# A change to a kernel

A Trainium2 kernel in raw Bass. Each change is traced through the code before it is run; then its result is given, and at the end why.

## The inputs

From the reference program:

~~~python
D_MODEL = 1024
BATCH = 1
SEQ = 1024
DEPTH = 1
DEC_BATCH = 1
DEC_SEQ = 32
PAST_LEN = 1024
CHUNK = 64
Q_BLOCK = 128
EPS = 1e-6
GLA_HEADS = 4
GLA_DK = 64
GLA_DV = 128
GLA_LOWRANK = 16
GLA_GATE_NORM = 16.0
FOX_HEADS = 8
FOX_HD = 64
FOX_SCALE = FOX_HD ** -0.5
MIX_WIDTH = GLA_HEADS * GLA_DV + FOX_HEADS * FOX_HD
IN_SIZES = (GLA_HEADS * GLA_DK, GLA_HEADS * GLA_DK, GLA_HEADS * GLA_DV, GLA_HEADS * GLA_DV,
            GLA_LOWRANK, FOX_HEADS * FOX_HD, FOX_HEADS * FOX_HD, FOX_HEADS * FOX_HD, FOX_HEADS)
IN_WIDTH = sum(IN_SIZES)
PEER_HEADS = 8
PEER_NKEYS = 128
PEER_NEXP = PEER_NKEYS * PEER_NKEYS
PEER_DKEY = 256
PEER_TOPK = 16
PEER_BLOCK = 512
kernel_name = 'hybrid_gla_fox_peer_stream_step'
_drawn_inputs = setup_inputs
def setup_inputs(seed: int = 0) -> dict:
    key = jax.random.key(seed)
    ks = jax.random.split(key, 20)
    f32 = jnp.float32
    def nrm(k, shape, scale):
        return scale * jax.random.normal(k, shape, f32)
    return dict(
        x_prompt=nrm(ks[0], (BATCH, SEQ, D_MODEL), 1.0),
        x_sample=nrm(ks[1], (DEC_BATCH, DEC_SEQ, D_MODEL), 1.0),
        cache_fox_k=nrm(ks[2], (DEPTH, DEC_BATCH, PAST_LEN, FOX_HEADS, FOX_HD), 1.0),
        cache_fox_v=nrm(ks[3], (DEPTH, DEC_BATCH, PAST_LEN, FOX_HEADS, FOX_HD), 1.0),
        cache_fox_logf=jax.nn.log_sigmoid(1.0 + jax.random.normal(ks[4], (DEPTH, DEC_BATCH, PAST_LEN, FOX_HEADS), f32)),
        state_gla=nrm(ks[5], (DEPTH, DEC_BATCH, GLA_HEADS, GLA_DK, GLA_DV), 0.5),
        g_norm1=1.0 + nrm(ks[6], (DEPTH, D_MODEL), 0.02),
        w_in=nrm(ks[7], (DEPTH, D_MODEL, IN_WIDTH), D_MODEL ** -0.5),
        w_gla_a2=nrm(ks[8], (DEPTH, GLA_LOWRANK, GLA_HEADS * GLA_DK), GLA_LOWRANK ** -0.5),
        b_gla_a=nrm(ks[9], (DEPTH, GLA_HEADS * GLA_DK), 0.1),
        g_gla_onorm=1.0 + nrm(ks[10], (DEPTH, GLA_DV), 0.02),
        g_fox_qnorm=1.0 + nrm(ks[11], (DEPTH, FOX_HD), 0.02),
        g_fox_knorm=1.0 + nrm(ks[12], (DEPTH, FOX_HD), 0.02),
        b_fox_f=1.0 + nrm(ks[13], (DEPTH, FOX_HEADS), 0.1),
        w_out=nrm(ks[14], (DEPTH, MIX_WIDTH, D_MODEL), MIX_WIDTH ** -0.5),
        g_norm2=1.0 + nrm(ks[15], (DEPTH, D_MODEL), 0.02),
        w_peer_q=nrm(ks[16], (DEPTH, D_MODEL, PEER_HEADS * PEER_DKEY), D_MODEL ** -0.5),
        peer_subkeys=nrm(ks[17], (DEPTH, PEER_HEADS, 2, PEER_NKEYS, PEER_DKEY // 2), (PEER_DKEY // 2) ** -0.5),
        peer_u=nrm(ks[18], (DEPTH, PEER_NEXP, D_MODEL), D_MODEL ** -0.5),
        peer_v=nrm(ks[19], (DEPTH, PEER_NEXP, D_MODEL), PEER_HEADS ** -0.5),
    )
def setup_inputs(seed=0):
    import zlib
    import numpy as np
    out = dict(_drawn_inputs(seed))
    spreads = {}
    factors = {'g_gla_onorm': 2.863, 'g_fox_qnorm': 4.296, 'g_fox_knorm': 3.125, 'g_norm2': 3.511}
    for name, (base, spread) in spreads.items():
        noise = np.random.default_rng([zlib.crc32(name.encode()), seed]).standard_normal(out[name].shape)
        drawn = base * np.exp(spread * noise) if base else spread * noise
        out[name] = __import__('jax').numpy.asarray(drawn.astype(out[name].dtype))
    for name, factor in factors.items():
        out[name] = (out[name] * factor).astype(out[name].dtype)
    return out
~~~

## The kernel

This version passes the check below. Parts that the changes do not touch are left out, as marked.

~~~python
from contextlib import ExitStack
import concourse.bass as bass
from concourse import mybir
F32 = mybir.dt.float32
BF16 = mybir.dt.bfloat16
U32 = mybir.dt.uint32
ALU = mybir.AluOpType
ACT = mybir.ActivationFunctionType
AX = mybir.AxisListType
P = 128
D = 1024
KD = D // P
T = 1024
TILES = T // P
ALL = TILES + 1
S_T = 32
COPIES = P // S_T
# ... lines 18 to 21 left out
FH, FD = 8, 64
# ... lines 23 to 32 left out
PH, NKEY, DKEY, TOPK = 8, 128, 128, 16
SLOTS = PH * TOPK
LEVELS = [64, 32, 16, 8, 4, 2, 1]
# ... lines 36 to 40 left out
def mix_phase(nc, ctx, io, dram, shared):
    def sb(n, s, d=F32):
        return ctx.enter_context(nc.sbuf_tensor(n, s, d))
# ... lines 44 to 47 left out
    ident = sb("ident", [P, P])
# ... lines 49 to 93 left out
    S = sb("gla_state", [GK, GH, GV])
# ... lines 95 to 109 left out
    O = ps("ps_o", [P, GH, GV])
# ... lines 111 to 116 left out
    def sem(n):
        return ctx.enter_context(nc.semaphore(n))
# ... lines 119 to 123 left out
    x_in = [sem(f"x_loaded{b}") for b in range(2)]
# ... lines 125 to 177 left out
    passed = sem("mix_waits_passed")
# ... lines 179 to 183 left out
    def last(sample):
        return S_T if sample else P
    def over_tiles(eng, tile, prompt_done=None):
# ... lines 187 to 196 left out
    def _(sp):
        for dst, src in ((g1[:], dram["g1"]), (ident[:], dram["ident"]),
                         (tri[:], dram["tri"]), (masks[:], dram["masks"]), (wa[:], io["w_gla_a2"][0]),
                         (ba[:], io["b_gla_a"]), (bf[:], io["b_fox_f"].to_broadcast([P, FH])),
                         (gon[:], io["g_gla_onorm"].to_broadcast([P, GV])),
                         (gqk[:, 0, :], io["g_fox_qnorm"].to_broadcast([P, FD])),
                         (gqk[:, 1, :], io["g_fox_knorm"].to_broadcast([P, FD])),
# ... lines 204 to 210 left out
    def _(pool):
        def load(t, b):
            pool.dma_start(xT[b][:].rearrange("p k t -> p (k t)"), dram["xT"][bass.ds(t, 1)].rearrange("o p n -> (o p) n")).then_inc(x_in[b], 16)
            pool.dma_start(xr[b][:], dram["xr"][bass.ds(t, 1)].rearrange("o p n -> (o p) n")).then_inc(x_in[b], 16)
        def stores(t, b, u, sample):
            out = "s" if sample else "p"
            rows = last(sample)
# ... lines 218 to 258 left out
    def _(act):
# ... lines 260 to 310 left out
    def _(pe):
# ... lines 312 to 394 left out
    def _(dve):
        def tile(t, b, u, sample):
# ... lines 397 to 418 left out
            for l in lv:
                half = LEVELS[l]
# ... lines 421 to 438 left out
            for n, l in enumerate(lv):
                half = LEVELS[l]
# ... lines 441 to 460 left out
            rows = fqk[b][:].rearrange("p c (h d) -> p (c h) d", d=FD)
            dve.tensor_tensor(rows, rows, frs[:].unsqueeze(2).to_broadcast([P, 2 * FH, FD]), ALU.mult).then_inc(f_n, 1)
            wait(dve, f_n, t + 1)
            for c in range(2):
                rows = fqk[b][:, c, :].rearrange("p (h d) -> p h d", d=FD)
                dve.tensor_tensor(rows, rows, gqk[:, c, :].unsqueeze(1).to_broadcast([P, FH, FD]), ALU.mult).then_inc(f_g, 1)
            wait(dve, ds_mm, t + 1)
            for h in range(GH):
                dve.scalar_tensor_tensor(out=S[:, h, :], in0=S[:, h, :], scalar=eb[:, h, n_last - 1:n_last], in1=ds_ps[:, h, :],
                                         op0=ALU.mult, op1=ALU.add).then_inc(s_up, 1)
            wait(dve, o_std, t + 1)
            dve.reciprocal(ors[:], ostd[:]).then_inc(o_rs, 1)
            wait(dve, o_rs, t + 1)
            wait(dve, sg, t + 1)
            for h in range(GH):
                dve.scalar_tensor_tensor(out=mixg[b][:, h * GV:(h + 1) * GV], in0=O[:, h, :], scalar=ors[:, h:h + 1],
                                         in1=zg[b][:, h * GV:(h + 1) * GV], op0=ALU.mult, op1=ALU.mult).then_inc(mixd, 1)
        def past():
# ... lines 479 to 483 left out
            dve.tensor_scalar(past_nc[:], C[0:PB * FH, 0:P], past_carry[:], -1.0, ALU.add, ALU.mult).then_inc(past_r, 1)
            dve.wait_ge(c_c, TILES + 1)
            dve.tensor_scalar(carry[:], C[0:FH, 256:257], -1.0, None, ALU.mult).then_inc(past_r, 1)
# ... lines 487 to 497 left out
        for k in range(KD):
            dve.wait_ge(w_ld[k], 16)
            dve.tensor_scalar(w[:, k, :], w[:, k, :], g1[:, k:k + 1], None, ALU.mult).then_inc(w_sc, 1)
        over_tiles(dve, tile, past)
def attend_phase(nc, ctx, io, dram):
    def sb(n, s, d=F32):
        return ctx.enter_context(nc.sbuf_tensor(n, s, d))
    def ps(n, s, d=F32):
        return ctx.enter_context(nc.psum_tensor(n, s, d))
    def sem(n):
        return ctx.enter_context(nc.semaphore(n))
    KA = FD + 1
    w = sb("w_out", [P, KD, D])
    ident = sb("ident_f", [P, P])
# ... lines 512 to 522 left out
    xm = [sb(f"x_mid{b}", [P, D]) for b in range(2)]
# ... lines 524 to 529 left out
    S = [ps("ps_scores0", [P, 1536]), ps("ps_scores1", [P, 1024])]
    Q = [ps(f"ps_quad{b}", [P, 4, P]) for b in range(2)]
    O = ps("ps_fox_o", [P, FH, FD])
# ... lines 533 to 540 left out
    s_mm = sem("scores_done")
    mx = sem("row_max_ready")
    nmx = sem("neg_max_ready")
    ex = sem("probs_ready")
    p_t = sem("prob_quads_transposed")
    p_ev = sem("prob_quads_ready")
# ... lines 547 to 554 left out
    passed = sem("attend_waits_passed")
    CR = 2
# ... lines 557 to 567 left out
    def _(sp):
        sp.dma_start(ident[:], dram["ident"]).then_inc(cst, 16)
# ... lines 570 to 572 left out
        sp.dma_start(v[:, 0:TILES, :], io["p_fox_v"].rearrange("(n p) c -> p n c", p=P)).then_inc(kv_in, 16)
        for t in range(ALL):
            sample = t == TILES
            rows = S_T if sample else P
# ... lines 577 to 581 left out
            if sample:
                sp.wait_ge(pv, quads_before(TILES) + CR)
# ... lines 584 to 587 left out
                sp.dma_start(kT[FD:KA, :, PAST:PAST + S_T], dram["negc"][:, T:T + S_T].rearrange("(o h) t -> o h t", o=1)).then_inc(kv_in, 16)
                sp.dma_start(v[:, 0:PB, :], io["cache_fox_v"].rearrange("(n p) c -> p n c", p=P)).then_inc(kv_in, 16)
                sp.dma_start(v[0:S_T, PB, :], io["s_fox_v"]).then_inc(kv_in, 16)
            k_src = io["s_fox_k"] if sample else io["p_fox_k"][t * P:(t + 1) * P, :]
            sp.dma_start(kr[0:rows, :], k_src).then_inc(t_in, 16)
# ... lines 593 to 597 left out
            if t:
                sp.dma_start(dram["xm"][t - 1], xm[(t - 1) % 2][:]).then_inc(xm_st, 16)
        sp.wait_ge(xm_r, 2 * ALL)
        sp.dma_start(dram["xm"][ALL - 1], xm[(ALL - 1) % 2][:]).then_inc(xm_st, 16)
        sp.wait_ge(xm_st, 16 * ALL)
    @block.gpsimd
    def _(pool):
        pool.sem_inc(q_cp, CR)
        pool.wait_ge(one, 1)
        for t in range(ALL):
            pool.wait_ge(kq_ev, 4 * (t + 1))
            with pool.Fori(0, FH // 2) as hp:
                for b in range(2):
                    g = FH * t + 2 * hp + b
                    pool.wait_ge(s_mm, g - 1 + CR)
                    pool.sem_inc(passed, 1)
                    pool.tensor_copy(qh[b][:], qT[:, bass.ds(2 * hp + b, 1), :].rearrange("k o t -> k (o t)")).then_inc(q_cp, 1)
    @block.scalar
    def _(act):
        act.sem_inc(ex, CR)
        for t in range(ALL):
            rows = S_T if t == TILES else P
            at = PAST if t == TILES else t * P
            for n in range(4):
                act.wait_ge(kq_t, 4 * t + n + 1)
                hs = slice(4 * (n % 2), 4 * (n % 2) + 4)
                if n < 2:
                    act.activation(kT[0:FD, hs, at:at + rows], Q[n % 2][0:FD, :, 0:rows], ACT.Copy).then_inc(kq_ev, 1)
                else:
                    act.wait_ge(q_cp, FH * t + CR)
                    act.activation(qT[0:FD, hs, :], Q[n % 2][0:FD], ACT.Copy, scale=FOX_SCALE).then_inc(kq_ev, 1)
            total = shape(t)[1]
            wait(act, o_n, t)
            with act.Fori(0, FH // 2) as hp:
                for b in range(2):
                    g = FH * t + 2 * hp + b
                    act.wait_ge(nmx, g + 1)
                    act.wait_ge(p_t, quads_before(t) + (2 * hp + b - 1) * quads(t) + CR)
                    act.sem_inc(passed, 1)
                    src = S[0 if t == TILES else b]
                    act.activation(pr[b][:, 0:total], src[:, 0:total], ACT.Exp, bias=nm[b][:],
                                   accum_out=l[:, bass.ds(2 * hp + b, 1)]).then_inc(ex, 1)
            for n in range(2):
                act.wait_ge(mx_t, 2 * t + n + 1)
                wait(act, y_mm, 2 * t)
                act.activation(mixT[:, 4 * n:4 * n + 4, :], Q[n][:], ACT.Copy).then_inc(mx_ev, 1)
    @block.tensor
    def _(pe):
        pe.sem_inc(s_mm, CR)
# ... lines 647 to 649 left out
        for t in range(ALL):
            sample = t == TILES
            rows = S_T if sample else P
# ... lines 653 to 656 left out
            pe.wait_ge(p_ev, q0 + CR)
            wait(pe, mx_ev, 2 * t)
            for n in range(4):
                if n >= 2:
                    pe.wait_ge(kq_ev, 4 * t + n - 1)
                src, r = (kr, rows) if n < 2 else (qr, P)
                for h in range(4):
                    c = (4 * (n % 2) + h) * FD
                    tr = pe.transpose(Q[n % 2][0:FD, h, 0:r], src[0:r, c:c + FD], ident[0:r, 0:r])
# ... lines 666 to 670 left out
            def scores(h, g, b):
                pe.wait_ge(q_cp, g + 1 + CR)
                dst = S[0 if sample else b]
                pe.wait_ge(ex, g - (0 if sample else 1) + CR)
                pe.sem_inc(passed, 1)
                for lo, hi in chunks:
                    own = hi == total
                    mm = pe.matmul(dst[:, lo:hi], qh[b][:], kT[:, bass.ds(h, 1), lo:hi].rearrange("k o t -> k (o t)"), start=True, stop=not own)
                wd = blocks[-1]
                mm = pe.matmul(dst[:, total - wd:total], identb[:], causal[:, 1 if sample else 0, 0:wd], start=False, stop=True)
                mm.then_inc(s_mm, 1)
            def values(h, g, b, qh0):
                pe.wait_ge(ex, g + 1 + CR)
                pe.sem_inc(passed, 1)
                def turn(q):
                    e = (b * nq + q) % 2
                    pe.wait_ge(p_ev, q0 + qh0 + q - 1 + CR)
                    pe.sem_inc(passed, 1)
                    for n in range(4 * q, min(4 * q + 4, len(blocks))):
                        tr = pe.transpose(Q[e][0:blocks[n], n - 4 * q, :], pr[b][:, n * P:n * P + blocks[n]], ident[:])
                    tr.then_inc(p_t, 1)
                def use(q):
                    e = (b * nq + q) % 2
                    pe.wait_ge(p_ev, q0 + qh0 + q + 1 + CR)
                    pe.sem_inc(passed, 1)
                    for n in range(4 * q, min(4 * q + 4, len(blocks))):
                        mm = pe.matmul(O[:, bass.ds(h, 1), :].rearrange("p o d -> p (o d)"), pT[e][0:blocks[n], n - 4 * q, :],
                                       v[0:blocks[n], n, bass.ts(h, FD)], start=(n == 0), stop=(n == len(blocks) - 1))
                    mm.then_inc(pv, 1)
# ... lines 700 to 705 left out
            with pe.Fori(0, FH // 2) as hp:
# ... lines 707 to 711 left out
            pe.wait_ge(p_ev, quads_before(t + 1) + CR)
            for n in range(2):
                for k in range(4):
                    tr = pe.transpose(Q[n][:, k, :], mix[:, (4 * n + k) * P:(4 * n + k + 1) * P], ident[:])
# ... lines 716 to 718 left out
            pe.wait_ge(ex, FH * (t + 1) + CR)
            for n in range(2):
                for k in range(KD):
                    mm = pe.matmul(S[1][:, n * 512:(n + 1) * 512], mixT[:, k, :], w[:, k, n * 512:(n + 1) * 512], start=(k == 0), stop=(k == KD - 1))
                mm.then_inc(y_mm, 1)
    @block.vector
    def _(dve):
        dve.memset(qT[FD:KA, :, :], 1.0).then_inc(one, 1)
        dve.sem_inc(p_ev, CR)
        for t in range(ALL):
# ... lines 729 to 731 left out
            with dve.Fori(0, FH // 2) as hp:
                for b in range(2):
                    g = FH * t + 2 * hp + b
                    dve.wait_ge(s_mm, g + 1 + CR)
                    dve.tensor_reduce(m[b][:], S[0 if t == TILES else b][:, 0:total], AX.X, ALU.max).then_inc(mx, 1)
                    dve.wait_ge(mx, g + 1)
                    dve.wait_ge(ex, g - 1 + CR)
                    dve.tensor_scalar(nm[b][:], m[b][:], -1.0, None, ALU.mult).then_inc(nmx, 1)
                    for q in range(nq):
# ... lines 741 to 745 left out
                        if full:
                            dve.tensor_copy(pT[e][:, 0:len(full), :], Q[e][:, 0:len(full), :]).then_inc(p_ev, 1)
                        else:
                            dve.tensor_copy(pT[e][0:S_T, 0, :], Q[e][0:S_T, 0, :]).then_inc(p_ev, 1)
            dve.wait_ge(ex, FH * (t + 1) + CR)
            dve.reciprocal(rl[:], l[:]).then_inc(rls, 1)
# ... lines 752 to 754 left out
            dve.tensor_tensor(mix[:, GH * GV:].rearrange("p (h d) -> p h d", d=FD), O[:],
                              rl[:].unsqueeze(2).to_broadcast([P, FH, FD]), ALU.mult).then_inc(o_n, 1)
            for n in range(2):
                dve.wait_ge(y_mm, 2 * t + n + 1 if n else 2 * t + 2)
                wait(dve, xm_st, 16 * (t - 1))
                dve.tensor_tensor(xm[t % 2][:, n * 512:(n + 1) * 512], S[1][:, n * 512:(n + 1) * 512], xr[:, n * 512:(n + 1) * 512], ALU.add).then_inc(xm_r, 1)
def peer_phase(nc, ctx, io, dram):
    def sb(n, s, d=F32):
        return ctx.enter_context(nc.sbuf_tensor(n, s, d))
    def ps(n, s, d=F32):
        return ctx.enter_context(nc.psum_tensor(n, s, d))
    def sem(n):
        return ctx.enter_context(nc.semaphore(n))
    RING = 8
    STEP = 2 * RING
    GRP = 4
    K2 = TOPK * TOPK
    w = sb("w_peer_q", [P, KD, PH * 2 * DKEY])
    sub = sb("subkeys_T", [P, PH * 2, NKEY])
    g2 = sb("g_norm2_rows", [P, D])
    ident = sb("ident_p", [P, P])
    fold = sb("fold_copies", [P, P])
    iota = sb("iota16", [P, TOPK])
    eps = sb("eps_peer", [P, 1])
    xm = [sb(f"x_mid_in{b}", [P, D]) for b in range(2)]
    h2 = [sb(f"h2_rows{b}", [P, D]) for b in range(2)]
    h2T = sb("h2_T", [P, KD, P])
    hss = sb("h2_sumsq", [P, 1])
    hstd = sb("h2_std", [P, 1])
    hrs = sb("h2_rstd", [P, 1])
    qr = sb("peer_q_rows", [P, 2 * DKEY])
    qT = sb("peer_q_T", [P, 2, P])
    s1 = sb("key_scores", [P, 2, NKEY])
    s2 = sb("key_scores_rest", [P, 2, NKEY])
    kv = sb("key_top", [P, 2, TOPK])
    ki = sb("key_top_index", [P, 2, TOPK], U32)
    kf = sb("key_top_index_f", [P, 2, TOPK])
    cand = sb("candidates", [P, TOPK, TOPK])
    cand2 = sb("candidates_rest", [P, TOPK, TOPK])
# ... lines 794 to 800 stand in the diff
    pe_ = sb("top_exp", [P, TOPK])
    psum_ = sb("top_exp_sum", [P, 1])
    pinv = sb("top_exp_sum_inv", [P, 1])
    idx = [sb(f"expert_index{b}", [P, SLOTS], U32) for b in range(2)]
    gw = [sb(f"expert_weight{b}", [P, SLOTS]) for b in range(2)]
    idx_s = sb("sample_index", [P, SLOTS // COPIES], U32)
    gw_s = sb("sample_weight", [P, SLOTS // COPIES])
    ixs = sb("staged_index", [P, 2, RING], U32)
    ring = sb("uv_ring", [P, RING, 2 * D])
    dots = sb("u_dot_h", [P, 2, GRP])
# ... lines 811 to 816 stand in the diff
    QR = ps("ps_q_rows", [P, 512])
    SC = ps("ps_key_scores", [P, 512])
    cst = sem("peer_consts_loaded")
    wld = sem("peer_weights_loaded")
    init = sem("peer_inited")
    x_in = [sem(f"x_mid_loaded{b}") for b in range(2)]
    p_sq = sem("h2_squared")
    p_std = sem("h2_std_ready")
    p_rs = sem("h2_rstd_ready")
    p_h2 = sem("h2_ready")
    p_t = sem("h2_transposed")
    p_ev = sem("h2_T_ready")
    q_mm = sem("peer_q_done")
    q_ev = sem("peer_q_rows_ready")
    qt_t = sem("peer_q_transposed")
    qt_ev = sem("peer_q_T_ready")
    s_mm = sem("key_scores_done")
    s_ev = sem("key_scores_ready")
    chain = sem("routing_steps")
    ex = sem("top_exp_ready")
    nmr = sem("neg_top_ready")
    routed = sem("head_routed")
    spread = sem("sample_slots_spread")
    staged = sem("index_staged")
    slot = [sem(f"uv_landed{r}") for r in range(RING)]
    dotted = sem("u_dotted")
    geld = sem("gelu_ready")
    cfd = sem("coefficients_ready")
    dgd = sem("diagonal_ready")
    summed = sem("v_summed")
# ... lines 847 to 872 stand in the diff
                         (g2[:], io["g_norm2"].to_broadcast([P, D])), (sub[:], dram["subkeys_T"])):
            sp.dma_start(dst, src).then_inc(cst, 16)
# ... lines 875 to 923 stand in the diff
                act.activation(qr[:], QR[:, 0:2 * DKEY], ACT.Copy).then_inc(q_ev, 1)
            if part == 1:
                act.wait_ge(qt_t, n + 1 + CR)
                act.wait_ge(s_mm, n + CR)
                act.activation(qT[:], TB[0][:, 0:2, :], ACT.Copy).then_inc(qt_ev, 1)
            if part == 2:
                act.wait_ge(s_mm, n + 1 + CR)
                act.wait_ge(routed, n + CR)
                act.activation(s1[:], SC[:, 0:2 * NKEY].rearrange("p (c k) -> p c k", c=2), ACT.Copy).then_inc(s_ev, 1)
# ... lines 933 to 981 stand in the diff
            pe.sem_inc(passed, 1)
            for n in range(2):
# ... lines 984 to 993 stand in the diff
                mm.then_inc(q_mm, 1)
            if part == 1:
                pe.wait_ge(q_ev, n + 1 + CR)
                pe.wait_ge(qt_ev, n + CR)
                pe.sem_inc(passed, 1)
                for c in range(2):
                    tr = pe.transpose(TB[0][:, c, :], qr[:, c * DKEY:(c + 1) * DKEY], ident[:])
                tr.then_inc(qt_t, 1)
            if part == 2:
                pe.wait_ge(qt_ev, n + 1 + CR)
                pe.wait_ge(s_ev, n + CR)
                pe.sem_inc(passed, 1)
                for c in range(2):
# ... lines 1007 to 1047 stand in the diff
                dve.sem_inc(passed, 1)
            def did(ins):
                done[0] += 1
                ins.then_inc(chain, 1)
            def top16(values, rest, v, i, count):
                for c in range(count):
                    did(dve.max(out=v(c)[:, 0:8], in_=values(c)))
                ready()
                for c in range(count):
                    did(dve.max_index(out=i(c)[:, 0:8], in_max=v(c)[:, 0:8], in_values=values(c)))
                    did(dve.match_replace(out=rest(c), in_to_replace=v(c)[:, 0:8], in_values=values(c), imm_value=NEG_FILL))
                ready()
                for c in range(count):
                    did(dve.max(out=v(c)[:, 8:16], in_=rest(c)))
# ... lines 1062 to 1136 stand in the diff
    with ExitStack() as ctx:
        attend_phase(nc, ctx, io, dram)
    with ExitStack() as ctx:
        peer_phase(nc, ctx, io, dram)
_WEIGHTS = ["g_norm1", "w_in", "w_gla_a2", "b_gla_a", "g_gla_onorm", "g_fox_qnorm", "g_fox_knorm", "b_fox_f",
            "w_out", "g_norm2", "w_peer_q"]
def kernel(**inputs):
    import numpy as np
    import concourse.bacc as bacc
    from concourse.bass_utils import run_bass_kernel_spmd
    nc = bacc.Bacc("TRN2", target_bir_lowering=False, num_devices=1)
    arrays = {}
    def inp(name, a):
        a = np.ascontiguousarray(a)
        arrays["in_" + name] = a
        return nc.dram_tensor("in_" + name, a.shape, mybir.dt.from_np(a.dtype), kind="ExternalInput").ap()
    def out(name, shape):
        return nc.dram_tensor("out_" + name, shape, F32, kind="ExternalOutput").ap()
    x = {k: np.asarray(v) for k, v in inputs.items()}
    io = {name: inp(name, x[name]) for name in _WEIGHTS}
    io["cache_fox_logf"] = inp("cache_fox_logf", x["cache_fox_logf"])
    io["state_gla"] = inp("state_gla", x["state_gla"][0, 0])
    for s, n in (("p", T), ("s", S_T)):
        io[s + "_fox_k"] = out(s + "_fox_k", (n, FH * FD))
        io[s + "_fox_v"] = out(s + "_fox_v", (n, FH * FD))
        io[s + "_fox_logf"] = out(s + "_fox_logf", (n, FH))
        io[s + "_state"] = out(s + "_state", (GH, GK, GV))
        io["y_" + s] = out("y_" + s, (n, D))
    rows = np.concatenate([x["x_prompt"][0]] + [x["x_sample"][0]] * COPIES).reshape(ALL, P, D)
    dram = {
        "xr": inp("x_rows", rows),
        "xT": inp("x_T", rows.reshape(ALL, P, KD, P).transpose(0, 3, 2, 1).reshape(ALL, P, D)),
    }
    dram["uv"] = inp("peer_uv", np.concatenate([x["peer_u"][0], x["peer_v"][0]], axis=1))
    dram["subkeys_T"] = inp("subkeys_T", x["peer_subkeys"][0].transpose(3, 0, 1, 2).reshape(P, PH * 2, NKEY))
    dram["iota"] = inp("iota16", np.tile(np.arange(TOPK, dtype=np.float32), (P, 1)))
    dram["fold"] = inp("fold_copies", (np.arange(P)[:, None] % S_T == np.arange(P)[None, :] % S_T).astype(np.float32))
    dram["g1"] = inp("g_norm1_T", x["g_norm1"].reshape(KD, P).T)
    s, t = np.arange(P)[:, None], np.arange(P)[None, :]
    tri = np.stack([s <= t, (s <= t) & (s // S_T == t // S_T)], axis=1)
    level = [(s // (2 * h) == t // (2 * h)) & (s % (2 * h) < h) & (t % (2 * h) >= h) for h in LEVELS] + [s == t]
    n, m = np.arange(PB * FH)[:, None], np.arange(PB * FH)[None, :]
    before = (n % FH == m % FH) & (n // FH < m // FH)
    dram["ident"] = inp("ident", np.eye(P, dtype=np.float32))
    dram["tri"] = inp("tri", tri.astype(np.float32))
    dram["masks"] = inp("level_masks", np.stack(level, axis=1).astype(np.uint32))
    dram["earlier"] = inp("earlier_blocks", np.concatenate([before, n % FH == np.arange(FH)[None, :]], axis=1).astype(np.float32))
    import ml_dtypes
    dram["ident_b"] = inp("ident_bf16", np.eye(P, dtype=ml_dtypes.bfloat16))
    dram["causal"] = inp("causal_neg", (np.stack([t > s, t > s % S_T], axis=1) * NEG).astype(ml_dtypes.bfloat16))
    dram["kT_past"] = inp("past_k_T", x["cache_fox_k"][0, 0].transpose(2, 1, 0))
    io["cache_fox_v"] = inp("cache_fox_v", x["cache_fox_v"].reshape(PAST, FH * FD))
    for name, shape in (("xm", (ALL, P, D)), ("q", (ALL, P, FH * FD)), ("mixg", (ALL, P, GH * GV)), ("negc", (FH, ALL * P)), ("negc_past", (PB * FH, P))):
        dram[name] = nc.dram_tensor("scratch_" + name, shape, F32).ap()
# ... lines 1191 to 1194 left out
    return (got("y_p", 1, T, D), got("y_s", 1, S_T, D),
            got("p_fox_k", 1, 1, T, FH, FD), got("p_fox_v", 1, 1, T, FH, FD), got("p_fox_logf", 1, 1, T, FH),
            got("p_state", 1, 1, GH, GK, GV),
            got("s_fox_k", 1, 1, S_T, FH, FD), got("s_fox_v", 1, 1, S_T, FH, FD), got("s_fox_logf", 1, 1, S_T, FH),
            got("s_state", 1, 1, GH, GK, GV))
~~~

## The check

Each version is built for the chip and then run in the instruction-level simulator with its race detector on. The run must end, and the outputs must be finite and agree with the reference within bounds. A version can fail by a data race, a semaphore race, a deadlock, NaN or inf, wrong values, a read of memory that it has not written, or a refusal by the build. The simulator fills memory that was never written with NaN and refuses most reads of bytes that still belong to an earlier tile.

## Change 1, to the kernel above

~~~diff
--- before.py
+++ after.py
@@ -794,7 +794,6 @@
     tv = sb("expert_top", [P, TOPK])
     ti = sb("expert_top_index", [P, TOPK], U32)
     ab = sb("expert_pair", [P, 2, TOPK], U32)
-    abf = sb("expert_pair_f", [P, 2, TOPK])
     hot = sb("expert_pair_one_hot", [P, 2, TOPK, TOPK])
     pick = sb("expert_pair_keys", [P, 2, TOPK])
     nmx = sb("neg_top", [P, 1])
@@ -811,6 +810,7 @@
     gel = sb("gelu_u_dot_h", [P, 2, GRP])
     coef = sb("coefficients", [P, 2, GRP])
     diag = sb("coef_diag", [P, RING, P])
+    sums = [sb(f"v_sums{b}", [P, D]) for b in range(2)]
     res = sb("y_rows", [P, D])
     acc = [ps(f"ps_acc{b}", [P, 2, 512]) for b in range(2)]
     TB = [ps(f"ps_turn{b}", [P, 4, P]) for b in range(2)]
@@ -847,26 +847,50 @@
     a_in = sem("acc_started")
     a_ev = sem("y_rows_ready")
     y_st = sem("y_landed")
+    added = sem("v_added")
+    cleared = sem("sums_cleared")
+    r_free = sem("y_rows_free")
+    spread_w = sem("sample_weights_spread")
     passed = sem("peer_waits_passed")
     CR = 2
     block = ctx.enter_context(nc.Block())
-    def pipeline(eng, pre, step, last, finish):
-        pre(0, 0, 1)
-        with eng.Fori(0, PH) as j:
-            step(None, 0, 0, 0, j)
+    def pipeline(eng, pre, open_, step, finish):
+        pre(0, 0)
+        step(None, 0, 0, (0, 0, 0))
         with eng.Fori(0, TILES // 2) as i:
             for b in range(2):
                 t = 2 * i + b
-                pre(t + 1, 1 - b, i + 1 + b)
-                with eng.Fori(0, PH) as j:
-                    step(t, b, t + 1, 1 - b, j)
+                open_(t, b, i + 1 + b)
+                with eng.Fori(0, PH - 1) as j:
+                    step(t, b, j, (t, b, j + 1))
+                pre(t + 1, 1 - b)
+                step(t, b, PH - 1, (t + 1, 1 - b, 0))
                 finish(t, b)
-        last()
-        with eng.Fori(0, PH // COPIES) as j:
-            step(TILES, 0, None, 0, j)
+        open_(TILES, 0, None)
+        for j in range(PH):
+            step(TILES, 0, j, (TILES, 0, j + 1) if j + 1 < PH else None)
         finish(TILES, 0)
     def nothing(*_):
         pass
+    PT = RING - 2
+    DONE = PT * (SLOTS // RING) * TILES
+    ADDED = 2 * (SLOTS // RING) * TILES
+    def place(r):
+        return r - r // GRP
+    def summed_of(t, j, c, r):
+        return PT * ((SLOTS // RING) * t + 2 * j + c) + place(r) + 1
+    def added_of(t, j, c, r):
+        return 2 * ((SLOTS // RING) * t + 2 * j + c - 1) + r // GRP + 1 + CR
+    def free_of_sample(eng, j, n):
+        r = GRP * (j % 2) + n
+        if j >= 2:
+            eng.wait_ge(summed, DONE + PT + GRP * (j - 2) + n + 1)
+        elif n < GRP - 1:
+            eng.wait_ge(summed, DONE + place(r) + 1)
+        else:
+            eng.wait_ge(added, ADDED - 2 + r // GRP + 1 + CR)
+    def group(t, j, q=0):
+        return (SLOTS // GRP) * t + (j if t is TILES else (STEP // GRP) * j + q)
     @block.sync
     def _(sp):
         for dst, src in ((ident[:], dram["ident"]), (fold[:], dram["fold"]), (iota[:], dram["iota"]),
@@ -875,49 +899,65 @@
         sp.dma_start(w[:], io["w_peer_q"][0].rearrange("(k p) n -> p k n", p=P)).then_inc(wld, 16)
     @block.gpsimd
     def _(pool):
-        def step(t, b, rt, rb, j):
+        def gather(r, index):
+            pool.indirect_dma_start(out=ring[:, r, :], out_offset=None, in_=dram["uv"],
+                                    in_offset=bass.IndirectOffsetOnAxis(ap=index, axis=0)).then_inc(slot[r], 16)
+        def load(t, b):
+            pool.dma_start(xm[b][:], dram["xm"][bass.ds(t, 1)].rearrange("o p n -> (o p) n")).then_inc(x_in[b], 16)
+        def open_(t, b, u):
+            if t is TILES:
+                return
+            pool.wait_ge(a_in, t + CR)
+            pool.wait_ge(p_h2, t + 1)
+            pool.sem_inc(passed, 1)
+            load(t + 1, 1 - b)
+        def step(t, b, j, route):
             if t is None:
                 return
-            base = SLOTS * t + STEP * j
-            src = idx_s if rt is None else idx[b]
+            if t is TILES:
+                pool.wait_ge(spread, COPIES * (j + 1))
+                for n in range(GRP):
+                    free_of_sample(pool, j, n)
+                    gather(GRP * (j % 2) + n, idx_s[:, GRP * j + n:GRP * j + n + 1])
+                return
             for c in range(2):
-                pool.wait_ge(summed, base + RING * c + 1)
-                if rt is None:
-                    pool.wait_ge(spread, 2 * COPIES)
-                else:
-                    pool.wait_ge(routed, PH * (t + 1) + CR)
+                pool.wait_ge(summed, summed_of(t, j, c, 0))
+                pool.wait_ge(added, added_of(t, j, c, 0) - 1)
+                pool.wait_ge(routed, PH * t + j + 1 + CR)
                 pool.sem_inc(passed, 1)
-                pool.tensor_copy(ixs[:, c, :], src[:, bass.ds(STEP * j + RING * c, RING)]).then_inc(staged, 1)
+                pool.tensor_copy(ixs[:, c, :], idx[b][:, bass.ds(STEP * j + RING * c, RING)]).then_inc(staged, 1)
                 pool.wait_ge(staged, 2 * PH * t + 2 * j + c + 1)
                 for r in range(RING):
-                    pool.wait_ge(summed, base + RING * c + r + 1)
+                    if r % GRP < GRP - 1:
+                        pool.wait_ge(summed, summed_of(t, j, c, r))
+                    else:
+                        pool.wait_ge(added, added_of(t, j, c, r))
                     pool.sem_inc(passed, 1)
-                    pool.indirect_dma_start(out=ring[:, r, :], out_offset=None, in_=dram["uv"],
-                                            in_offset=bass.IndirectOffsetOnAxis(ap=ixs[:, c, r:r + 1], axis=0)).then_inc(slot[r], 16)
+                    gather(r, ixs[:, c, r:r + 1])
+        load(0, 0)
         pool.wait_ge(init, 2)
-        pipeline(pool, nothing, step, nothing, nothing)
+        pipeline(pool, nothing, open_, step, nothing)
     @block.scalar
     def _(act):
-        act.sem_inc(q_ev, CR)
-        act.sem_inc(qt_ev, CR)
-        act.sem_inc(s_ev, CR)
-        act.sem_inc(p_ev, CR)
-        act.sem_inc(geld, CR)
+        for given, n in ((q_ev, CR), (qt_ev, CR), (s_ev, CR), (p_ev, CR), (geld, CR), (dgd, PT), (r_free, 1)):
+            act.sem_inc(given, n)
         act.wait_ge(cst, 80)
         act.wait_ge(init, 2)
-        def pre(t, b, u):
-            act.wait_ge(a_in, t - 1 + CR)
-            act.dma_start(xm[b][:], dram["xm"][bass.ds(t, 1)].rearrange("o p n -> (o p) n")).then_inc(x_in[b], 16)
-            act.wait_ge(dotted, SLOTS * (t - 1) + SLOTS + 1)
+        def squares(t, b, u):
             act.wait_ge(x_in[b], 16 * u)
+            act.wait_ge(dotted, SLOTS * (t - 1) + 1 if not isinstance(t, int) or t else 1)
             act.activation(h2[b][:], xm[b][:], ACT.Square, accum_out=hss[:]).then_inc(p_sq, 1)
             act.wait_ge(p_sq, t + 1)
             act.activation(hstd[:], hss[:], ACT.Sqrt, bias=eps[:], scale=1.0 / D).then_inc(p_std, 1)
+        def open_(t, b, u):
+            if t is not TILES:
+                squares(t + 1, 1 - b, u)
+        def pre(t, b):
             act.wait_ge(q_mm, PH * t + CR)
             for n in range(2):
                 act.wait_ge(p_t, 2 * t + n + 1)
                 act.activation(h2T[:, 4 * n:4 * n + 4, :], TB[n][:], ACT.Copy).then_inc(p_ev, 1)
-        def route(n, part):
+        def route_part(n, part):
             if part == 0:
                 act.wait_ge(q_mm, n + 1 + CR)
                 act.wait_ge(qt_t, n + CR)
@@ -933,49 +973,59 @@
             if part == 3:
                 act.wait_ge(nmr, n + 1)
                 act.activation(pe_[:], tv[:], ACT.Exp, bias=nmx[:], accum_out=psum_[:]).then_inc(ex, 1)
-        def step(t, b, rt, rb, j):
-            for q in range(STEP // GRP):
-                if rt is not None:
-                    if q < 3:
-                        route(PH * rt + j, q)
-                if t is not None:
-                    slots(t, j, q, fold if rt is None else ident)
-            if rt is not None:
-                route(PH * rt + j, 3)
-        def slots(t, j, q, matrix):
-            base = SLOTS * t + STEP * j + GRP * q
-            g = (SLOTS // GRP) * t + (STEP // GRP) * j + q
-            act.wait_ge(dotted, base + GRP + 1 + SLOTS)
+        def slots(t, j, q):
+            g = group(t, j, q)
+            act.wait_ge(dotted, GRP * (g + 1) + 1)
             act.wait_ge(cfd, g - 1 + CR)
             act.activation(gel[:, q % 2, :], dots[:, q % 2, :], ACT.Gelu).then_inc(geld, 1)
             act.wait_ge(cfd, g + 1 + CR)
-            for n in range(GRP):
+            for n in range(GRP if t is TILES else GRP - 1):
                 r = (GRP * q + n) % RING
-                act.wait_ge(summed, base + n + 1)
+                if t is TILES:
+                    if n == GRP - 1 and j < 2:
+                        pass
+                    else:
+                        free_of_sample(act, j, n)
+                else:
+                    act.wait_ge(summed, summed_of(t, j, q // 2, r))
+                matrix = fold if t is TILES else ident
                 act.activation(diag[:, r, :], matrix[:], ACT.Copy, scale=coef[:, q % 2, n:n + 1]).then_inc(dgd, 1)
+        def step(t, b, j, route):
+            n = None if route is None else PH * route[0] + route[2]
+            if t is None or t is TILES:
+                if n is not None:
+                    for part in range(3):
+                        route_part(n, part)
+                if t is TILES:
+                    slots(t, j, j % 2)
+                if n is not None:
+                    route_part(n, 3)
+                return
+            route_part(n, 0)
+            slots(t, j, 0)
+            route_part(n, 1)
+            route_part(n, 2)
+            slots(t, j, 1)
+            slots(t, j, 2)
+            slots(t, j, 3)
+            route_part(n, 3)
         def finish(t, b):
-            act.wait_ge(summed, SLOTS * t + (SLOTS if t is not TILES else SLOTS // COPIES) + RING)
-            for n in range(2):
-                act.activation(res[:, n * 512:(n + 1) * 512], acc[b][:, n, :], ACT.Copy).then_inc(a_ev, 1)
             act.wait_ge(a_ev, 2 * t + 2 + 2 * CR)
             if t is TILES:
                 act.dma_start(io["y_s"], res[0:S_T, :]).then_inc(y_st, 16)
             else:
                 act.dma_start(io["y_p"][bass.ts(t, P), :], res[:]).then_inc(y_st, 16)
             act.wait_ge(y_st, 16 * (t + 1))
-        act.sem_inc(a_ev, 2 * CR)
-        act.sem_inc(dgd, RING)
-        pipeline(act, pre, step, nothing, finish)
+            act.sem_inc(r_free, 1)
+        squares(0, 0, 1)
+        pipeline(act, pre, open_, step, finish)
     @block.tensor
     def _(pe):
-        pe.sem_inc(summed, RING)
-        pe.sem_inc(q_mm, CR)
-        pe.sem_inc(qt_t, CR)
-        pe.sem_inc(s_mm, CR)
-        pe.sem_inc(a_in, CR)
+        for given, n in ((summed, PT), (q_mm, CR), (qt_t, CR), (s_mm, CR), (a_in, CR)):
+            pe.sem_inc(given, n)
         pe.wait_ge(cst, 80)
         pe.wait_ge(wld, 16)
-        def pre(t, b, u):
+        def pre(t, b):
             pe.wait_ge(p_h2, t + 1)
             pe.wait_ge(qt_ev, PH * t + CR)
             pe.wait_ge(p_ev, 2 * t + CR)
@@ -984,10 +1034,14 @@
                 for k in range(4):
                     tr = pe.transpose(TB[n][:, k, :], h2[b][:, (4 * n + k) * P:(4 * n + k + 1) * P], ident[:])
                 tr.then_inc(p_t, 1)
-            pe.wait_ge(p_ev, 2 * t + 2 + CR)
-        def route(n, j, part):
+        def route_part(route, part):
+            if route is None:
+                return
+            t, _, j = route
+            n = PH * t + j
             if part == 0:
                 pe.wait_ge(q_ev, n + CR)
+                pe.wait_ge(p_ev, 2 * t + 2 + CR)
                 pe.sem_inc(passed, 1)
                 for k in range(KD):
                     mm = pe.matmul(QR[:, 0:2 * DKEY], h2T[:, k, :], w[:, k, bass.ts(j, 2 * DKEY)], start=(k == 0), stop=(k == KD - 1))
@@ -1007,41 +1061,57 @@
                     mm = pe.matmul(SC[:, c * NKEY:(c + 1) * NKEY], qT[:, c, :], sub[:, bass.ds(2 * j + c, 1), :].rearrange("p o k -> p (o k)"),
                                    start=True, stop=True)
                 mm.then_inc(s_mm, 1)
-        def start(t, b):
+        def open_(t, b, u):
             pe.wait_ge(a_ev, 2 * (t - 1) + 2 * CR)
             for n in range(2):
                 mm = pe.matmul(acc[b][:, n, :], ident[:], xm[b][:, n * 512:(n + 1) * 512], start=True, stop=False, skip_group_check=True)
             mm.then_inc(a_in, 1)
-        def step(t, b, rt, rb, j):
+        def add(b, r):
+            for c in range(2):
+                mm = pe.matmul(acc[b][:, c, :], diag[:, r, :], ring[:, r, D + c * 512:D + (c + 1) * 512], start=False, stop=False, skip_group_check=True)
+            mm.then_inc(summed, 1)
+        def step(t, b, j, route):
+            if t is None or t is TILES:
+                for part in range(3):
+                    route_part(route, part)
+                if t is TILES:
+                    for n in range(GRP):
+                        pe.wait_ge(dgd, DONE + PT + GRP * j + n + 1)
+                        add(b, GRP * (j % 2) + n)
+                return
+            route_part(route, 0)
             for q in range(STEP // GRP):
-                if rt is not None and q < 3:
-                    route(PH * rt + j, j, q)
-                if t is not None:
-                    for n in range(GRP):
-                        r = (GRP * q + n) % RING
-                        pe.wait_ge(dgd, SLOTS * t + STEP * j + GRP * q + n + 1 + RING)
-                        for c in range(2):
-                            mm = pe.matmul(acc[b][:, c, :], diag[:, r, :], ring[:, r, D + c * 512:D + (c + 1) * 512], start=False, stop=False, skip_group_check=True)
-                        mm.then_inc(summed, 1)
-        def pre_and_start(t, b, u):
-            pre(t, b, u)
-            start(t, b)
-        pipeline(pe, pre_and_start, step, nothing, nothing)
+                for n in range(GRP - 1):
+                    r = (GRP * q + n) % RING
+                    pe.wait_ge(dgd, summed_of(t, j, q // 2, r) + PT)
+                    add(b, r)
+                    if q == 0 and n == 1:
+                        route_part(route, 1)
+                if q == 0:
+                    route_part(route, 2)
+        pipeline(pe, pre, open_, step, nothing)
     @block.vector
     def _(dve):
         dve.memset(eps[:], EPS).then_inc(init, 1)
         dve.memset(cand2[:], 0.0).then_inc(init, 1)
-        dve.sem_inc(dotted, SLOTS + 1)
-        dve.sem_inc(cfd, CR)
-        dve.sem_inc(routed, CR)
+        for given, n in ((dotted, 1), (cfd, CR), (routed, CR), (added, CR), (a_ev, 2 * CR)):
+            dve.sem_inc(given, n)
         dve.wait_ge(cst, 80)
-        STEPS = 31
-        def pre(t, b, u):
+        STEPS = 25
+        def rows(t, b):
             dve.wait_ge(p_std, t + 1)
             dve.reciprocal(hrs[:], hstd[:]).then_inc(p_rs, 1)
             dve.wait_ge(p_rs, t + 1)
             dve.scalar_tensor_tensor(out=h2[b][:], in0=xm[b][:], scalar=hrs[:], in1=g2[:], op0=ALU.mult, op1=ALU.mult).then_inc(p_h2, 1)
-        def route(n, rb, j):
+        def open_(t, b, u):
+            if t is TILES:
+                return
+            dve.wait_ge(a_ev, 2 * (t - 1) + 2 * CR)
+            dve.memset(sums[b][:], 0.0).then_inc(cleared, 1)
+            dve.wait_ge(cleared, t + 1)
+            rows(t + 1, 1 - b)
+        def router(t, rb, j):
+            n = PH * t + j
             done = [0]
             def ready():
                 dve.wait_ge(chain, STEPS * n + done[0])
@@ -1062,75 +1132,103 @@
                 ready()
                 for c in range(count):
                     did(dve.max_index(out=i(c)[:, 8:16], in_max=v(c)[:, 8:16], in_values=rest(c)))
+            def keys():
+                dve.wait_ge(s_ev, n + 1 + CR)
+                dve.sem_inc(passed, 1)
+                top16(lambda c: s1[:, c, :], lambda c: s2[:, c, :], lambda c: kv[:, c, :], lambda c: ki[:, c, :], 2)
+            def sums_of_keys():
                 ready()
-            dve.wait_ge(s_ev, n + 1 + CR)
-            dve.sem_inc(passed, 1)
-            top16(lambda c: s1[:, c, :], lambda c: s2[:, c, :], lambda c: kv[:, c, :], lambda c: ki[:, c, :], 2)
-            did(dve.tensor_tensor(cand[:], kv[:, 0, :].unsqueeze(2).to_broadcast([P, TOPK, TOPK]),
-                                  kv[:, 1, :].unsqueeze(1).to_broadcast([P, TOPK, TOPK]), ALU.add))
-            did(dve.tensor_copy(kf[:], ki[:]))
-            ready()
-            flat = cand[:].rearrange("p a b -> p (a b)")
-            flat2 = cand2[:].rearrange("p a b -> p (a b)")
-            top16(lambda c: flat, lambda c: flat2, lambda c: tv[:], lambda c: ti[:], 1)
-            did(dve.tensor_scalar(nmx[:], tv[:, 0:1], -1.0, None, ALU.mult))
-            did(dve.tensor_scalar(ab[:, 0, :], ti[:], 4, None, ALU.logical_shift_right))
-            did(dve.tensor_scalar(ab[:, 1, :], ti[:], TOPK - 1, None, ALU.bitwise_and))
-            ready()
-            dve.sem_inc(nmr, 1)
-            did(dve.tensor_copy(abf[:], ab[:]))
-            ready()
-            did(dve.tensor_tensor(hot[:], abf[:].unsqueeze(3).to_broadcast([P, 2, TOPK, TOPK]),
-                                  iota[:].unsqueeze(1).unsqueeze(1).to_broadcast([P, 2, TOPK, TOPK]), ALU.is_equal))
-            ready()
-            did(dve.tensor_tensor(hot[:], hot[:], kf[:].unsqueeze(2).to_broadcast([P, 2, TOPK, TOPK]), ALU.mult))
-            ready()
-            did(dve.tensor_reduce(pick[:], hot[:], AX.X, ALU.add))
-            ready()
-            did(dve.scalar_tensor_tensor(out=idx[rb][:, bass.ts(j, TOPK)], in0=pick[:, 0, :], scalar=float(NKEY), in1=pick[:, 1, :],
-                                         op0=ALU.mult, op1=ALU.add))
-            dve.wait_ge(ex, n + 1)
-            did(dve.reciprocal(pinv[:], psum_[:]))
-            ready()
-            did(dve.tensor_scalar(gw[rb][:, bass.ts(j, TOPK)], pe_[:], pinv[:], None, ALU.mult))
-            ready()
-            dve.sem_inc(routed, 1)
-            while done[0] < STEPS:
-                dve.sem_inc(chain, 1)
+                did(dve.tensor_tensor(cand[:], kv[:, 0, :].unsqueeze(2).to_broadcast([P, TOPK, TOPK]),
+                                      kv[:, 1, :].unsqueeze(1).to_broadcast([P, TOPK, TOPK]), ALU.add))
+                did(dve.tensor_copy(kf[:], ki[:]))
+                ready()
+                flat = cand[:].rearrange("p a b -> p (a b)")
+                flat2 = cand2[:].rearrange("p a b -> p (a b)")
+                top16(lambda c: flat, lambda c: flat2, lambda c: tv[:], lambda c: ti[:], 1)
+                dve.tensor_scalar(nmx[:], tv[:, 0:1], -1.0, None, ALU.mult).then_inc(nmr, 1)
+            def experts():
+                ready()
+                did(dve.tensor_scalar(ab[:, 0, :], ti[:], 4, None, ALU.logical_shift_right))
+                did(dve.tensor_scalar(ab[:, 1, :], ti[:], TOPK - 1, None, ALU.bitwise_and))
+                ready()
+                did(dve.tensor_tensor(hot[:], ab[:].unsqueeze(3).to_broadcast([P, 2, TOPK, TOPK]),
+                                      iota[:].unsqueeze(1).unsqueeze(1).to_broadcast([P, 2, TOPK, TOPK]), ALU.is_equal))
+                dve.wait_ge(ex, n + 1)
+                dve.reciprocal(pinv[:], psum_[:]).then_inc(chain, 1)
                 done[0] += 1
-            assert done[0] == STEPS
+                ready()
+                did(dve.tensor_tensor(hot[:], hot[:], kf[:].unsqueeze(2).to_broadcast([P, 2, TOPK, TOPK]), ALU.mult))
+                ready()
+                did(dve.tensor_reduce(pick[:], hot[:], AX.X, ALU.add))
+                did(dve.tensor_scalar(gw[rb][:, bass.ts(j, TOPK)], pe_[:], pinv[:], None, ALU.mult))
+                ready()
+                did(dve.scalar_tensor_tensor(out=idx[rb][:, bass.ts(j, TOPK)], in0=pick[:, 0, :], scalar=float(NKEY), in1=pick[:, 1, :],
+                                             op0=ALU.mult, op1=ALU.add))
+                assert done[0] == STEPS, done
+                ready()
+                if t is TILES:
+                    for c in range(COPIES):
+                        p = slice(c * S_T, (c + 1) * S_T)
+                        o = TOPK * j + GRP * c
+                        dve.tensor_copy(gw_s[p, GRP * j:GRP * j + GRP], gw[rb][p, o:o + GRP]).then_inc(spread_w, 1)
+                        dve.tensor_copy(idx_s[p, GRP * j:GRP * j + GRP], idx[rb][p, o:o + GRP]).then_inc(spread, 1)
+                    dve.wait_ge(spread_w, COPIES * (j + 1))
+                dve.sem_inc(routed, 1)
+            return keys, sums_of_keys, experts
         def dot(t, b, j, q):
-            base = SLOTS * t + STEP * j + GRP * q
-            g = (SLOTS // GRP) * t + (STEP // GRP) * j + q
-            dve.wait_ge(geld, g - 1 + CR)
+            dve.wait_ge(geld, group(t, j, q) - 1 + CR)
             for n in range(GRP):
                 r = (GRP * q + n) % RING
-                dve.wait_ge(slot[r], 16 * ((SLOTS // RING) * t + 2 * j + (GRP * q) // RING + 1))
+                uses = (SLOTS // RING) * t + (j // 2 if t is TILES else 2 * j + q // 2) + 1
+                dve.wait_ge(slot[r], 16 * uses)
                 dve.tensor_tensor_reduce(out=ring[:, r, 0:D], in0=ring[:, r, 0:D], in1=h2[b][:], scale=1.0, scalar=0.0,
                                          op0=ALU.mult, op1=ALU.add, accum_out=dots[:, q % 2, n:n + 1]).then_inc(dotted, 1)
-        def weigh(t, b, j, q, weights):
-            base = SLOTS * t + STEP * j + GRP * q
-            g = (SLOTS // GRP) * t + (STEP // GRP) * j + q
+        def weigh(t, b, j, q):
+            g = group(t, j, q)
             dve.wait_ge(geld, g + 1 + CR)
-            dve.wait_ge(dgd, base - GRP + RING)
-            dve.tensor_tensor(coef[:, q % 2, :], gel[:, q % 2, :], weights[:, bass.ds(STEP * j + GRP * q, GRP)], ALU.mult).then_inc(cfd, 1)
-        def step(t, b, rt, rb, j):
-            if t is not None:
-                weights = gw_s if rt is None else gw[b]
+            if t is TILES:
+                dve.wait_ge(dgd, DONE + PT + GRP * (j - 1) if j else DONE + PT - 3)
+                dve.tensor_tensor(coef[:, q % 2, :], gel[:, q % 2, :], gw_s[:, GRP * j:GRP * j + GRP], ALU.mult).then_inc(cfd, 1)
+                return
+            dve.wait_ge(dgd, 3 * (g - 1) + PT)
+            dve.wait_ge(added, g - 1 + CR)
+            dve.tensor_tensor(coef[:, q % 2, :], gel[:, q % 2, :], gw[b][:, bass.ds(STEP * j + GRP * q, GRP)], ALU.mult).then_inc(cfd, 1)
+            dve.wait_ge(cfd, g + 1 + CR)
+            dve.wait_ge(added, g + CR)
+            r = (GRP * q + GRP - 1) % RING
+            dve.scalar_tensor_tensor(out=sums[b][:], in0=ring[:, r, D:], scalar=coef[:, q % 2, GRP - 1:GRP], in1=sums[b][:],
+                                     op0=ALU.mult, op1=ALU.add).then_inc(added, 1)
+        def step(t, b, j, route):
+            pieces = router(*route) if route else (nothing,) * 3
+            if t is None:
+                for piece in pieces:
+                    piece()
+            elif t is TILES:
+                dot(t, b, j, j % 2)
+                pieces[0]()
+                weigh(t, b, j, j % 2)
+                pieces[1]()
+                pieces[2]()
+            else:
                 for q in range(STEP // GRP):
                     dot(t, b, j, q)
-                    weigh(t, b, j, q, weights)
-            if rt is not None:
-                route(PH * rt + j, rb, j)
-        def last():
-            dve.wait_ge(routed, PH * ALL + CR)
-            n = SLOTS // COPIES
-            for c in range(COPIES):
-                p = slice(c * S_T, (c + 1) * S_T)
-                dve.tensor_copy(idx_s[p, :], idx[0][p, c * n:(c + 1) * n]).then_inc(spread, 1)
-                dve.tensor_copy(gw_s[p, :], gw[0][p, c * n:(c + 1) * n]).then_inc(spread, 1)
-            dve.wait_ge(spread, 2 * COPIES)
-        pipeline(dve, pre, step, last, nothing)
+                    if q >= 1:
+                        pieces[q - 1]()
+                    weigh(t, b, j, q)
+        def finish(t, b):
+            dve.wait_ge(r_free, t + 1)
+            dve.wait_ge(summed, DONE + PT + GRP * PH if t is TILES else PT * (SLOTS // RING) * (t + 1) + PT)
+            if t is not TILES:
+                dve.wait_ge(added, (SLOTS // GRP) * (t + 1) + CR)
+            for n in range(2):
+                half = slice(n * 512, (n + 1) * 512)
+                if t is TILES:
+                    ins = dve.tensor_copy(res[:, half], acc[b][:, n, :])
+                else:
+                    ins = dve.tensor_tensor(res[:, half], acc[b][:, n, :], sums[b][:, half], ALU.add)
+                ins.then_inc(a_ev, 1)
+        rows(0, 0)
+        pipeline(dve, nothing, open_, step, finish)
 def program(nc, io, dram):
     with ExitStack() as ctx:
         mix_phase(nc, ctx, io, dram, None)
~~~

### Trace

1. Hunks in order.
- Allocation: `abf` goes; `sums` (two [P, 1024] fp32, 8 KiB) arrives.
- Semaphores: `added`, `cleared`, `r_free`, `spread_w`.
- `pipeline`: new order of `pre`, `open_`, `step`, `finish`; the sample tile is a Python loop over 8 heads; `last` is gone. New helpers `place`, `summed_of`, `added_of`, `free_of_sample`, `group`; PT = 6, DONE = 768, ADDED = 256.
- Pool: loads `xm`, stages `ixs`, gathers into `ring`; the sample tile reads `idx_s` per head.
- ScalarE: `squares`, `slots` with three diagonals per prompt group, no copy out of `acc`.
- TensorE: adds six rows per ring turn; `route_part` is interleaved.
- VectorE: STEPS 25, router in three pieces, `hot` built from `ab`, sample spread inside the router, every fourth prompt row added into `sums`, `finish` writes `res`.

2. Space. `w` 64 KiB, `ring` 64, `sub` 8, `xm` 8, `h2` 8, `sums` 8, `g2`, `h2T`, `diag` and `res` 4 each, and the small ones about 12 KiB. That is about 188 KiB against about 208 usable. PSUM is unchanged: `acc` 4 banks, `TB` 2, `QR` 1, `SC` 1, so 8.

3. Ring reuse on prompt tiles: does a gather overwrite a row still in use? With k = 16t+2j+c, `summed_of` is 6k+place(r)+1. At k=0, r=0 it asks for 1 and `summed` starts at 6. At k=1, r=4 it asks for 10, and use 0's row 4 is TensorE's fourth add, giving 6+4 = 10. At k=127, r=6 it asks for 768, which equals 6+6·126+6. For r=3, `added_of` is 2(k-1)+3; at k=0 that is 1 against an initial 2, at k=1 it is 3, after group 0's addition. For r=7 at k=1 it is 4. The reuse is exact.

4. Staging: `ixs[:, c, :]` was last read by use k-2. `summed >= 6k+1` covers all six added rows of uses up to k-2, and `added_of(t, j, c, 0) - 1` = 2(k-1)+CR covers rows 3 and 7 of those uses. That closes it.

5. Prompt coefficients. `dgd` starts at 6 with three per group. `weigh` asks for 3(g-1)+6, so groups through g-2 have been read by ScalarE before `coef[q%2]` is overwritten; `added >= g-1+CR` covers VectorE's own reader. The read-after-write on `coef` is closed by `dve.wait_ge(cfd, g + 1 + CR)`, and the one on `sums` by `dve.wait_ge(added, g + CR)`. These waits matter: the Trainium skill's VectorE page says that back-to-back instructions on that engine do not make a read of a fresh result safe. For a tile's first group, `cleared >= t+1` orders the memset.

6. Router count. `top16` with count 2 gives 2+4+2+2 = 10; `cand` and `kf` 12; `top16` with count 1 gives 5, so 17; the two `ab` ops 19; `hot` 20; `pinv` 21; `hot` multiply 22; `pick` 23; `gw` 24; `idx` 25. This matches STEPS. Is `tv[:, 8:16]` ready for ScalarE's Exp when `nmr` rises? The `ready()` before the second `max_index` precedes the `nmx` instruction, so yes. The new `hot` operands are uint32 and fp32 tensors in SBUF; the values 0 to 15 convert exactly to fp32.

7. `xm` and `h2` reuse. Pool loads tile t+1 after `a_in >= t+CR` (tile t-1's identity matmul done) and `p_h2 >= t+1`. `squares(t+1)` waits `dotted >= 128t+1`, all dots of tile t-1. `x_in` counts: tile 1 waits 16 on buffer 1, tile 2 has u = 2 and waits 32 on buffer 0. Both match.

8. Prompt progress, step j. TensorE part 0 feeds ScalarE part 0; VectorE dot 0 feeds Gelu, `weigh` and three diagonals; TensorE adds two, runs part 1, adds the third, runs part 2. VectorE's `keys()` comes after dot 1 and needs ScalarE part 2, which sits before `slots(t, j, 1)`. Dot 2 needs gathers of the next ring turn, freed by group 0's adds, already issued. No cycle is visible.

9. `finish`. After tile t, `summed` is 6+96(t+1), as waited. `a_ev` starts at 4 and reaches 2t+6, as ScalarE waits. `r_free` starts at 1 and guards `res`. Tile 8 ends at 22 on both sides.

10. The removed `last()` spread all sample weights and indices into `gw_s` and `idx_s`. Who does this now for head 0? The only writers are in `experts()`, under `if t is TILES:`. The router's `t` is `route[0]`. Sample head 0 is routed by `step(t, b, PH - 1, (t + 1, 1 - b, 0))` inside `eng.Fori(0, TILES // 2)`, where `t = 2 * i + b` and `i` is a runtime loop value. The body is emitted once for all trips, so `t + 1` is an expression and never the Python object `TILES`, even when its runtime value is 8.

11. Does something else cover head 0? The final loop passes `(TILES, 0, j + 1)` for j = 0 to 6, so heads 1 to 7 only. VectorE's `open_` returns at once for TILES, its `pre` is `nothing`, and pool's `open_` returns too. Head 0 therefore writes `idx[0]` and `gw[0]`, raises `routed`, and leaves `spread` and `spread_w` at 0.

12. Values at sample step j=0. Pool executes `pool.wait_ge(spread, COPIES * (j + 1))`, i.e. spread >= 4, with spread at 0. VectorE executes `dot(t, b, j, j % 2)` first, and `uses` = 16·8+0+1 = 129, so it waits `slot[0] >= 2064`. The prompt tiles give 128 gathers, so the slot is at 2048, and the 129th is behind pool's wait. The first spread increments come in `pieces[2]()` for head 1, behind that dot on VectorE's queue. Pool waits for VectorE and VectorE waits for pool's gather. Neither can move.

13. Could an initial credit release it? The initial credits on VectorE are for `dotted`, `cfd`, `routed`, `added` and `a_ev`; none is for `spread`, `spread_w` or a slot. Even past this point, head 1 would wait `spread_w >= 8` with only 4 delivered, and pool's last head would want 32 with 28 delivered.

14. Remaining sample counts, briefly. `DONE + PT - 3` for j=0 is 771, the diagonals through prompt group 254. `free_of_sample` for j<2, n=3 asks 257 or 258 on `added`, whose final value is 258. The last target 768+6+32 = 806 matches 32 adds. None of these helps the wait on `spread`.

15. Weighing: the prompt tiles' ordering closes at each place tried, so no race or bad value is expected first. The certain failure is the circular wait on entering the sample tile, since head 0's spread is selected by an identity test that a loop expression cannot meet. The forecast is a deadlock.

Verdict before the run: it deadlocks (chance of passing: 4 in 100).

### Result

The version deadlocked.

~~~text
DeadlockException: Deadlock detected!
simulate(): machine quiescent with 14 timeline(s) still parked — deadlock:
  Core 0: DVE waits for ACT, ACT waits for DVE.
  The program has branches, so an instruction said to be still to come may never run.
  Core 0: DVE is stuck at I-8664 (Reciprocal, kernel.py:1157): top_exp_ready (Sem209) is 1 and must be >= 2. ACT I-6798 (Activation, kernel.py:975) would add 1, but comes 8 instructions after I-6784, where ACT is stuck; 10 more instructions would add to it.
  Core 0: ACT is stuck at I-6784 (RegisterAlu, just before kernel.py:992): coefficients_ready (Sem224) is 5 and must be >= 6. DVE I-8477 (TensorTensor, kernel.py:1195) adds 1 on each pass of its loop, and DVE is stuck in that loop at I-8664; 23 more instructions would add to it.
  Core 0: SP is stuck at I-10024 (EventSemaphore, just after kernel.py:899): barrier_Pool_Activation_PE_DVE_SP_release (Sem97) is 0 and must be >= 1. PL I-10027 (EventSemaphore) would add 4, but comes 380 instructions after I-5827, where PL is stuck.
  Core 0: PE is stuck at I-7661 (Matmult, kernel.py:1071): diagonal_ready (Sem225) is 15 and must be >= 16. ACT I-6692 (Activation, kernel.py:992) adds 1 on each pass of its loop, and ACT is stuck in that loop at I-6784; 7
~~~

## Trying a fix

The message, cut at its end, shows VectorE in `experts()` for head 1 wanting `ex` at 2, and ScalarE wanting `cfd` at 6, that is g=3. On prompt steps VectorE runs `pieces[2]()` before `weigh` for q=3, while ScalarE's new `step` runs `slots(t, j, 3)` before `route_part(n, 3)`, the only source of `ex`. Each waits for the other; step 8 missed this. TensorE's 15 of 16 follows. ScalarE must do part 3 between slots 2 and 3: `nmr` rises before weigh 2, so nothing new blocks there. Behind it stands the fault of steps 10 to 13: sample head 0 is never spread. `open_` on VectorE is the place, being called once with `TILES` itself, after head 0's last `ready()`.

~~~diff
--- before.py
+++ after.py
@@ -1008,6 +1008,6 @@
             slots(t, j, 1)
             slots(t, j, 2)
+            route_part(n, 3)
             slots(t, j, 3)
-            route_part(n, 3)
         def finish(t, b):
             act.wait_ge(a_ev, 2 * t + 2 + 2 * CR)
@@ -1104,6 +1104,14 @@
             dve.wait_ge(p_rs, t + 1)
             dve.scalar_tensor_tensor(out=h2[b][:], in0=xm[b][:], scalar=hrs[:], in1=g2[:], op0=ALU.mult, op1=ALU.mult).then_inc(p_h2, 1)
+        def spread_head(b, j):
+            for c in range(COPIES):
+                p = slice(c * S_T, (c + 1) * S_T)
+                o = TOPK * j + GRP * c
+                dve.tensor_copy(gw_s[p, GRP * j:GRP * j + GRP], gw[b][p, o:o + GRP]).then_inc(spread_w, 1)
+                dve.tensor_copy(idx_s[p, GRP * j:GRP * j + GRP], idx[b][p, o:o + GRP]).then_inc(spread, 1)
+            dve.wait_ge(spread_w, COPIES * (j + 1))
         def open_(t, b, u):
             if t is TILES:
+                spread_head(b, 0)
                 return
             dve.wait_ge(a_ev, 2 * (t - 1) + 2 * CR)
@@ -1168,10 +1176,5 @@
                 ready()
                 if t is TILES:
-                    for c in range(COPIES):
-                        p = slice(c * S_T, (c + 1) * S_T)
-                        o = TOPK * j + GRP * c
-                        dve.tensor_copy(gw_s[p, GRP * j:GRP * j + GRP], gw[rb][p, o:o + GRP]).then_inc(spread_w, 1)
-                        dve.tensor_copy(idx_s[p, GRP * j:GRP * j + GRP], idx[rb][p, o:o + GRP]).then_inc(spread, 1)
-                    dve.wait_ge(spread_w, COPIES * (j + 1))
+                    spread_head(rb, j)
                 dve.sem_inc(routed, 1)
             return keys, sums_of_keys, experts
~~~

Part 3 now needs only `nmr`, raised before weigh 2, and gives `ex` before slots 3 needs weigh 3, so the prompt cycle is gone. The sample's head 0 supplies the first 4 counts of `spread` and `spread_w`, and heads 1 to 7 bring them to 32. No space or other count changes. The risk is a fault further on that neither deadlock let the run reach, in values or in a race; the recounted sample waits close. Chance of passing: 77 in 100.

The patched version passed the check.

The pass bears out both repairs together; the patched version was not run on a chip. Neither repair was tested alone. In one place the patch orders more than the data needs: pool's first sample gathers wait for tile 7's `finish` on VectorE. "ScalarE must do part 3 between slots 2 and 3" is too strong: between slots 1 and 2, or on VectorE the fourth `weigh` before `pieces[2]()`, would also break the cycle.

## Why change 1 failed

The rule comes from the code: each engine's program issues a wait before what follows it. Before the change VectorE routed only after all four `dot`/`weigh` pairs, which protected the late part 3. For the second fault, a Python identity test is settled when the loop body is emitted; `last()`, outside the loop, had spread every head. A chip would hang too, since the semaphores form the same cycle.

The trace in hindsight. The outcome was reached by a wrong cause. Step 8 should have decided it and is false: "No cycle is visible". It followed `keys()` but not the later pieces of the router. Step 15 is false in "the prompt tiles' ordering closes at each place tried" and in placing the first failure at the sample tile: it comes at tile 0, j = 0.

Steps 10 to 13 describe a second, separate fault that follows from the code, but the failing run stopped long before it. The patched version mends both, so its pass does not show that fault by itself.

To carry over. When work is interleaved between two engines' in-order programs, list for one full trip, through the last piece, each wait and the increment that meets it on both engines, and check that for no two waits does each one's increment sit behind the other wait, directly or through a third engine. One increment behind the other's wait is allowed: in the patched version weigh 3 still sits behind the wait on `ex`.
